# A change to a kernel

A Trainium2 kernel in Tile. Each change is traced through the code before it is run; then its result is given, and at the end why.

## The inputs

From the reference program:

~~~python
D_MODEL = 1024
BATCH = 1
SEQ = 256
DEPTH = 2
N_A = DEPTH // 2
N_B = DEPTH - N_A
CONV_W = 3
N_HEADS = 8
HEAD_DIM = D_MODEL // N_HEADS
BLOCK = 256
TOPK = 3
Q_CHUNK = 32
ROT_DIM = HEAD_DIM // 4
ROPE_THETA = 500000.0
MEM_LEN = 256
MEM_HEADS = 4
MEM_HEAD_DIM = D_MODEL // MEM_HEADS
D_FF = ((8 * D_MODEL + 3 * 256 - 1) // (3 * 256)) * 256
EPS = 1e-6
kernel_name = "yoco_shortconv_moba_hybrid"
_drawn_inputs = setup_inputs
def setup_inputs(seed: int = 0) -> dict:
    key = jax.random.key(seed)
    ks = jax.random.split(key, 24)
    f32 = jnp.float32
    def w(k, shape, fan_in):
        return jax.random.normal(k, shape, f32) * (fan_in ** -0.5)
    def gain(k, shape):
        return 1.0 + 0.02 * jax.random.normal(k, shape, f32)
    x = jax.random.normal(ks[0], (BATCH, SEQ, D_MODEL), f32)
    mem = jax.random.normal(ks[1], (BATCH, MEM_LEN, D_MODEL), f32)
    offset = jax.random.randint(ks[2], (BATCH, 1), 0, 8192, dtype=jnp.int32)
    positions = offset + jnp.arange(SEQ, dtype=jnp.int32)[None, :]
    return {
        "x": x,
        "mem": mem,
        "positions": positions,
        "norm_mix": gain(ks[3], (DEPTH, D_MODEL)),
        "norm_mem": gain(ks[4], (DEPTH, D_MODEL)),
        "norm_memkv": gain(ks[5], (DEPTH, D_MODEL)),
        "norm_ffn": gain(ks[6], (DEPTH, D_MODEL)),
        "norm_final": gain(ks[7], (D_MODEL,)),
        "conv_w_in": w(ks[8], (N_A, D_MODEL, 3 * D_MODEL), D_MODEL),
        "conv_w": w(ks[9], (N_A, CONV_W, D_MODEL), CONV_W),
        "conv_w_out": w(ks[10], (N_A, D_MODEL, D_MODEL), D_MODEL),
        "kv_norm": gain(ks[11], (D_MODEL,)),
        "w_kv": w(ks[12], (D_MODEL, 2 * D_MODEL), D_MODEL),
        "moba_w_q": w(ks[13], (N_B, D_MODEL, D_MODEL), D_MODEL),
        "moba_w_o": w(ks[14], (N_B, D_MODEL, D_MODEL), D_MODEL),
        "mem_w_q": w(ks[15], (DEPTH, D_MODEL, D_MODEL), D_MODEL),
        "mem_w_kv": w(ks[16], (DEPTH, D_MODEL, 2 * D_MODEL), D_MODEL),
        "mem_w_o": w(ks[17], (DEPTH, D_MODEL, D_MODEL), D_MODEL),
        "ffn_w_gu": w(ks[18], (DEPTH, D_MODEL, 2 * D_FF), D_MODEL),
        "ffn_w_down": w(ks[19], (DEPTH, D_FF, D_MODEL), D_FF),
    }
def setup_inputs(seed=0):
    import zlib
    import numpy as np
    out = dict(_drawn_inputs(seed))
    spreads = {}
    factors = {'norm_mem': 8.0, 'norm_memkv': 8.0, 'norm_ffn': 3.506, 'norm_final': 2.867, 'kv_norm': 8.0}
    for name, (base, spread) in spreads.items():
        noise = np.random.default_rng([zlib.crc32(name.encode()), seed]).standard_normal(out[name].shape)
        drawn = base * np.exp(spread * noise) if base else spread * noise
        out[name] = __import__('jax').numpy.asarray(drawn.astype(out[name].dtype))
    for name, factor in factors.items():
        out[name] = (out[name] * factor).astype(out[name].dtype)
    return out
~~~

## The kernel

This version passes the check below. Parts that the changes do not touch are left out, as marked.

~~~python
import math
from contextlib import ExitStack
import numpy as np
import concourse.bass as bass
import concourse.tile as tile
from concourse import mybir
from concourse._compat import with_exitstack
from concourse.masks import make_identity
F32 = mybir.dt.float32
F32R = mybir.dt.float32r
BF16 = mybir.dt.bfloat16
I32 = mybir.dt.int32
AF = mybir.ActivationFunctionType
OP = mybir.AluOpType
AX = mybir.AxisListType
P = 128
D = 1024
KD = D // P
T = 256
NH = 8
MH = 4
ROT = 32
HR = ROT // 2
DFF = 2816
NP = DFF // 256
EPS = 1e-6
MASKED = -1e30
LAG = 3
# ... lines 29 to 34 stand in the diff
AMPLE = 4
BANKWISE = 5
class Clock:
    COST = {"act": (50, 0.875), "dve": (67, 1.04), "pool": (460, 0.0)}
    def __init__(self):
        self.free = dict(pe=1300.0, act=0.0, dve=0.0, pool=0.0, dma=0.0)
        self.writes = {}
        self.last = 0.0
        self.table = None
    @property
    def now(self):
# ... lines 46 to 51 left out
    def ready(self, ap):
        name, a, b = self.span(ap)
        return max((t for c, d, t in self.writes.get(name, ()) if c <= b and a <= d), default=0.0)
# ... lines 55 to 58 left out
        self.free[engine] = start + ns
# ... lines 60 to 64 left out
class Timed:
    def __init__(self, clock, name, engine):
        self.clock, self.name, self.engine = clock, name, engine
# ... lines 68 to 84 left out
    def __init__(self, clock, **free):
        self.clock = clock
        self.open = []
        self.free = free
        self.feed = None
    def start(self, gen):
        item = [0.0, gen, False, False, False]
        self.open.append(item)
        self.step(item, self.clock.last)
        return item
# ... lines 95 to 117 left out
    def finish(self, item):
        while not item[2]:
            self.step(item)
            if not item[2] and item[4]:
                self.others(item)
    def hold(self, kind):
        while not self.free[kind]:
            yield 0
        self.free[kind] -= 1
    def grab(self, kind):
        while not self.free[kind]:
            self.others()
        self.free[kind] -= 1
    def give(self, kind):
        self.free[kind] += 1
class Feed:
    def __init__(self, clock, items, load, high, low):
        self.clock, self.items, self.load, self.high, self.low = clock, items, load, high, low
        self.loaded = self.highs = self.lows = self.taken = self.freed = 0
        self.raw, self.ready = {}, {}
        self.hooks = {}
# ... lines 139 to 149 left out
        self.ready[n] = self.high(self.items[n], self.raw[n])
# ... lines 151 to 156 left out
    def pump(self, soon):
        if soon and self.lows - self.taken >= AMPLE:
            return
        now, free = self.clock.now, self.clock.free
# ... lines 161 to 170 left out
    def take(self, name):
        n = self.taken
        assert self.items[n]["name"] == name, (name, self.items[n]["name"])
        self.taken += 1
        while self.highs <= n:
            self.next_high()
        while self.lows <= n:
            self.next_low()
        return self.ready.pop(n)
    def free(self, n=1):
        self.freed += n
class Act:
    def __init__(self, side, units):
        self.side, self.units, self.jobs = side, units, {}
    def parts(self, k, c=slice(None)):
# ... lines 186 to 193 stand in the diff
def yoco_kernel(
    ctx: ExitStack,
    tc: tile.TileContext,
    x, mem, positions, norm_mix, norm_mem, norm_memkv, norm_ffn, norm_final,
    conv_w_in, conv_w, conv_w_out, kv_norm, w_kv, moba_w_q, moba_w_o,
    mem_w_q, mem_w_kv, mem_w_o, ffn_w_gu, ffn_w_down, out,
):
    nc = tc.nc
    inv_freq = [float(np.float32(500000.0 ** (-2.0 * i / ROT))) for i in range(HR)]
# ... lines 203 to 212 stand in the diff
    ps_tp = ctx.enter_context(tc.tile_pool(name="ps_tp", bufs=2, space=bass.MemoryType.PSUM))
    ctx.enter_context(tc.manual_schedule())
# ... lines 215 to 221 stand in the diff
        return ps_gu.tile([P, 2, T], F32, tag="gu", name=name)
# ... lines 223 to 228 stand in the diff
    def unit_f32(name, shape):
        return acts.tile(shape, F32, tag="unit", name=name)
    def tok(h):
        return slice(h * P, (h + 1) * P)
    def bank(b):
        return slice(b * 512, (b + 1) * 512)
    def mm(o, l, r, start, stop, ns):
        nc.tensor.matmul(o, l, r, start=start, stop=stop)
        clock.note("pe", ns, [o], [l, r], 200)
    def transpose(o, i):
        nc.tensor.transpose(o, i, ident[:i.shape[0], :i.shape[0]])
        clock.note("pe", 109, [o], [i], 200)
    def mm3(o, a, b, start, stop):
        ns = 0.4167 * math.prod(b[0].shape[1:]) + 2
        mm(o, a[0], b[1], start, False, ns)
        side.poll()
        mm(o, a[1], b[0], False, False, ns)
        side.poll()
        mm(o, a[0], b[0], False, stop, ns)
# ... lines 248 to 251 left out
    def row_plan(name, w, c0, gain=None, pieces=1):
        return [dict(name=f"{name}_{k}", src=w[k * P:(k + 1) * P, c0:c0 + D], a=1, b=D,
                     gain=None if gain is None else (gain, k), pieces=pieces if k < 2 else 1) for k in range(KD)]
    def col_plan(name, w, c0):
        return [dict(name=f"{name}_{g}", src=w[g * 512:(g + 1) * 512, c0:c0 + T], a=4, b=T, gain=None, pieces=1)
                for g in range(2)]
    def load_chunk(it):
        raw = raws.tile([P, it["a"], it["b"]], F32, tag="raw", name=f"raw_{it['name']}")
        src = it["src"].rearrange("(a p) n -> p a n", p=P)
# ... lines 261 to 270 left out
    def split_high(it, raw):
        hi = wts.tile([P, it["a"], it["b"]], F32R, tag="hi", name=f"hi_{it['name']}")
        lo = wts.tile([P, it["a"], it["b"]], F32R, tag="lo", name=f"lo_{it['name']}")
# ... lines 274 to 284 left out
                vector.scalar_tensor_tensor(lo[:, :, c], raw[:, :, c], gain_col(*it["gain"]), hi[:, :, c],
                                            op0=OP.mult, op1=OP.subtract)
    def ffn_steps():
        steps, n = [], 0
        for jp in range(NP):
# ... lines 290 to 294 left out
    def ffn_plan(l):
        steps, last = ffn_steps()
        plan = []
        for kind, jp in steps + [("down", jp) for jp in last]:
            if kind == "gu":
                plan += col_plan(f"wg{l}_{jp}", ffn_w_gu[l], jp * T)
                plan += col_plan(f"wu{l}_{jp}", ffn_w_gu[l], DFF + jp * T)
            else:
                for k in (2 * jp, 2 * jp + 1):
# ... lines 304 to 319 stand in the diff
        mm3(acc, act.parts(k, tok(h)), [r[:, 0, bank(b)] for r in w], start, stop)
        side.poll()
    def mm_cols(acc, act, w, j):
        for k in range(KD):
            act.need(k)
            x_both = act.units[k // 4][:, k % 4].rearrange("p r t -> p (r t)")
            hi, lo = (r[:, k % 4, j * P:(j + 1) * P] for r in w[k // 4])
            mm(acc.rearrange("p r t -> p (r t)"), hi, x_both, k == 0, False, 0.4167 * 2 * T + 2)
            side.poll()
            mm(acc[:, 0, :], lo, act.parts(k)[0], False, k == KD - 1, 0.4167 * T + 2)
            side.poll()
    def col_sum(acc, t):
        scalar.copy(t, acc[:, 1, :])
# ... lines 333 to 367 stand in the diff
        scalar.activation(junk[:, :src.shape[1]], src, AF.Square, accum_out=ss[:, b:b + 1])
    def rstd_from(ss, rs):
        part = small.tile([P, 1], F32, tag="msp", name="msp")
        vector.tensor_scalar(part, ss[:, 0:1], 1.0 / D, EPS, op0=OP.mult, op1=OP.add)
        ms = small.tile([P, 1], F32, tag="ms", name="ms")
        vector.tensor_scalar(ms, ss[:, 1:2], 1.0 / D, part, op0=OP.mult, op1=OP.add)
        pool.tensor_tensor(rs, ms, neg_half, op=OP.pow)
    def load_gain(vec, name):
        g = gains.tile([P, D], F32, tag="gain", name=name)
        nc.sync.dma_start(g, bass.AP(tensor=vec.tensor, offset=vec.offset, ap=[[0, P], [1, D]]))
        return g
    def keep(dst, acc, scale, b):
        if b == 0:
            scalar.activation(dst, acc, AF.Copy, scale=scale)
        else:
            vector.tensor_scalar(dst, acc, scale, None, op0=OP.mult)
# ... lines 384 to 389 left out
    m_rs = const.tile([P, 2], F32, name="m_rs")
# ... lines 391 to 393 left out
    def gain_col(name, k):
        t, i = GAINS[name]
        return g_cols[:, t, i * KD + k:i * KD + k + 1]
# ... lines 397 to 405 left out
        at = 0
# ... lines 407 to 418 left out
    mT0 = new_act("mT0")
# ... lines 420 to 424 left out
        for _ in range(n):
            transpose(warm[:, :P], ident)
    warm_up(10)
    def cols_from_rows(t, rows):
        pt = tp_tile("pt_g")
        transpose(pt[:, 0, :rows.shape[0]], rows)
        vector.tensor_copy(g_cols[:, t, :rows.shape[0]], pt[:, 0, :rows.shape[0]])
    def start_transpose(i):
        h, g = divmod(i, 2)
        pt = tp_tile("pt_m")
        for j in range(4):
            transpose(pt[:, j, :], (m0, m1)[h][g][:, j * P:(j + 1) * P])
        return pt
    def start_split(i, pt):
        h, g = divmod(i, 2)
        u = mT0.units[g]
        split(u[:, :, 0, tok(h)], u[:, :, 1, tok(h)], pt)
# ... lines 442 to 447 stand in the diff
    feed.split_next()
    warm_up(6)
    def turn_rest():
        for i in (1, 3):
            while clock.ready(m0[1] if i == 1 else m1[1]) > clock.now:
                yield 100
            yield from turn_parts((m0, m1)[i // 2][1], mT0, i // 2, 1)
    rest_job = side.start(turn_rest())
    for h in range(2):
        mT0.add_job(h, 1, rest_job)
    def mem_rstd(ms, h):
# ... lines 459 to 461 left out
        yield
        rstd_from(ss, m_rs[:, h:h + 1])
    def start_rstd():
        yield 9000
# ... lines 466 to 471 stand in the diff
        for h in range(2):
            diag = small.tile([P, P], F32, tag="diag", name="diag", bufs=1)
            vector.tensor_scalar(diag, ident, m_rs[:, h:h + 1], None, op0=OP.mult)
            yield
            mm(pb[:, h, :], ones, diag, True, True, 218)
            yield
        vector.tensor_copy(m_rsb, pb[:, :2, :].rearrange("p a b -> p (a b)"))
# ... lines 479 to 490 stand in the diff
            u, j0 = kT.units[b // 2], 2 * (b % 2)
# ... lines 492 to 497 stand in the diff
            x = mT.parts(k)
            for a, b in passes:
                mm(acc, w[a][:, 0, j * P:(j + 1) * P], x[b], k == a == b == 0 and j % 2 == 0,
                   k == KD - 1 and a == 1 and j % 2 == 1, 0.4167 * T + 2)
                side.poll()
        for k in range(KD - 2):
# ... lines 504 to 511 left out
            for j in range(KD):
                if j == KD - 1:
                    feed.free()
                step(k, w, j)
        ws = [feed.take(f"{name}_{k}") for k in (KD - 2, KD - 1)]
        for b in range(4):
# ... lines 518 to 530 stand in the diff
        if b == 0:
            stats[h] = small.tile([P, 2], F32, tag="ss", name="ss")
        square_half(x_sb[:, h, bank(b)], stats[h], b)
        if b == 1:
            yield
            rstd[h] = small.tile([P, 1], F32, tag="rs", name="rs")
# ... lines 537 to 551 stand in the diff
        def __init__(self, name, vec):
            self.act = None
            self.name, self.vec = name, vec
        def fill(self, h, b):
            if self.act is None:
                self.act = new_act(self.name)
                self.gain = load_gain(self.vec, f"g_{self.name}")
            if b == 0:
                self.first = side.start(self.square_first(h))
            else:
                job = side.start(self.run(h, self.first))
                for g in range(2):
                    self.act.add_job(h, g, job)
        def square_first(self, h):
            yield
            yield from squares(h, 0)
        def run(self, h, first):
            yield
            side.finish(first)
# ... lines 571 to 583 stand in the diff
            vector.tensor_add(xs, xs, acc)
            into.fill(h, b)
        return done
    in_mix = Normed("mix0", norm_mix[0])
    cs = const.tile([P, 2, 2, ROT], F32, name="cs")
    causal = const.tile([P, P], F32, name="causal")
    cw = const.tile([P, 3 * KD], F32, name="cw")
    def tables():
# ... lines 592 to 598 left out
        cw_rows = load_rows(3 * KD, [conv_w[0]], "cw_rows")
        pos_i = const.tile([P, 2], I32, name="pos_i")
        with nc.allow_non_contiguous_dma(reason="256 positions"):
            nc.sync.dma_start(pos_i, positions[0].rearrange("(h p) -> p h", p=P))
        yield 12000
        yield from side.hold("tp")
# ... lines 605 to 610 stand in the diff
        side.give("tp")
        yield 25000
        pos_f = const.tile([P, 2], F32, name="pos_f")
        vector.tensor_copy(pos_f, pos_i)
# ... lines 615 to 636 left out
            scalar.activation(cs[:, :, 1, i * HR:(i + 1) * HR], ang, AF.Sin)
            scalar.activation(cs[:, :, 0, i * HR:(i + 1) * HR], cosang, AF.Sin)
        yield
    def start_x():
# ... lines 641 to 656 stand in the diff
            yield from col_sum(acc, c)
            side.give("gu")
        def conv(j, acc, pieces, jobs):
            z, u = pieces
            yield from col_sum(acc, u)
            side.give("gu")
# ... lines 663 to 684 left out
        for jp in range(4):
            wc, wu, wb = ([feed.take(f"{name}_{jp}_{g}") for g in range(2)] for name in ("wc", "wu", "wb"))
            for jj in range(2):
                j = 2 * jp + jj
                pieces = [feat.tile([P, T], F32, tag=f"f{i}", name=f"conv{i}") for i in range(2)]
                jobs = []
                for i, w in enumerate((wc, wu)):
# ... lines 692 to 696 left out
                    jobs.append(side.start(gate_sum(cu, pieces[i]) if i == 0 else conv(j, cu, pieces, jobs)))
                pb = acc_tile("pb").rearrange("p (r t) -> p r t", r=2)
                mm_cols(pb, act, wb, jj)
                if jj:
                    feed.free(2)
                job = side.start(out_gate(j, pb, pieces, jobs))
# ... lines 703 to 718 stand in the diff
        vector.reciprocal(ri, sums)
# ... lines 720 to 765 stand in the diff
        def unit_of(j):
            if j // 4 == len(guT.units):
                guT.units.append(acts.tile([P, 4, 2, T], F32R, tag="unit", name=f"guT{l}_{j // 4}"))
            return guT.units[j // 4], j % 4
        def gu_w(jp):
            return [[feed.take(f"{name}{l}_{jp}_{g}") for g in range(2)] for name in ("wg", "wu")]
# ... lines 772 to 779 left out
        def gate_up_rows(jp, w, h):
            side.grab("gu")
            gu = gu_tile("gu")
# ... lines 783 to 788 left out
            u, j0 = unit_of(2 * jp)
            def turn():
                sg = silu(gu[:, 0, :])
                yield
                gg = times(sg, gu[:, 1, :])
                side.give("gu")
                yield
                yield from side.hold("tp")
                pt = tp_tile("pt_g")
                for i in range(2):
                    transpose(pt[:, i, :], gg[:, i * P:(i + 1) * P])
                yield
                yield from split_steps(u[:, j0:j0 + 2, 0, tok(h)], u[:, j0:j0 + 2, 1, tok(h)], pt[:, :2, :])
            guT.add_job(h, jp // 2, side.start(turn()))
        def gate_up(jp):
            w = gu_w(jp)
            for jj in range(2):
                u, j = unit_of(2 * jp + jj)
                pieces = [feat.tile([P, T], F32, tag=f"f{i}", name=f"gu_sb{i}") for i in range(2)]
# ... lines 808 to 810 left out
                    gu = gu_tile("gu")
# ... lines 812 to 838 left out
        def down(jp, w, h, b, acc=None, c=(0, 512), first=0, end=NP - 1):
# ... lines 840 to 852 left out
        accs = [[acc_tile(f"ff{l}_{h}_{b}") for b in range(2)] for h in range(2)]
        steps, last = ffn_steps()
        for kind, jp in steps[ROW_PAIRS:]:
# ... lines 856 to 865 left out
        for h in range(2):
            for b in range(2):
# ... lines 868 to 879 left out
                else:
# ... lines 881 to 884 left out
                    done(h, b, accs[h][b])
    def moba(src, into):
        act = src.act
        kT = unit_f32("kT", [P, NH, T])
        v_sb = unit_f32("v_sb", [P, 2, D])
        qT = unit_f32("qT1", [P, NH, T])
# ... lines 891 to 902 stand in the diff
                vector.tensor_add(v[:, :, HR:ROT], t[:, 0, :, HR:], t[:, 1, :, :HR])
                yield
                yield from side.hold("tp")
# ... lines 906 to 911 stand in the diff
                    vector.tensor_copy(d, pt)
                else:
# ... lines 914 to 920 stand in the diff
            for hh in range(h + 1):
                for key in "qk":
                    side.finish(turning[key, hh, hp // 2])
            yield from side.hold("gu")
            s = gu_tile("s1")
            for i in range(2):
                n = 2 * hp + i
                mm(s[:, i, :m], qT[:, n, tok(h)], kT[:, n, :m], True, True, 218 * (h + 1))
# ... lines 929 to 981 stand in the diff
            fin["gain"] = load_gain(norm_final, "g_final")
        g = fin["gain"]
        cols = slice(b * 512 + c[0], b * 512 + c[1])
        end = cols.stop == D
        xs = x_sb[:, h, cols]
# ... lines 987 to 996 left out
        if end:
            rs = small.tile([P, 1], F32, tag="rs", name="rs")
            pool.tensor_tensor(rs, ms, neg_half, op=OP.pow)
            y0 = fin["y"]
            scalar.activation(y0, y0, AF.Copy, scale=rs)
            nc.scalar.dma_start(out[0, tok(h), bank(0)], y0)
# ... lines 1003 to 1016 stand in the diff
        "mem_w_q", "mem_w_kv", "mem_w_o", "ffn_w_gu", "ffn_w_down"]
def kernel(**inputs):
    import concourse.bacc as bacc
    from concourse.bass_utils import run_bass_kernel_spmd
    nc = bacc.Bacc("TRN2", target_bir_lowering=False, num_devices=1, dynamic_dma_scratch_size=1024)
    arrays, args = {}, []
    for name in _INS:
        a = np.ascontiguousarray(inputs[name])
        arrays[f"in_{name}_dram"] = a
        args.append(nc.dram_tensor(f"in_{name}_dram", a.shape, mybir.dt.from_np(a.dtype), kind="ExternalInput").ap())
    args.append(nc.dram_tensor("out_dram", (1, T, D), F32, kind="ExternalOutput").ap())
# ... lines 1028 to 1031 left out
~~~

## The check

Each version is built for the chip and then run in the instruction-level simulator with its race detector on. The run must end, and the outputs must be finite and agree with the reference within bounds. A version can fail by a data race, a semaphore race, a deadlock, NaN or inf, wrong values, a read of memory that it has not written, or a refusal by the build. The simulator fills memory that was never written with NaN and refuses most reads of bytes that still belong to an earlier tile. Tile gives a tile its slot at its first write; tiles of one tag take their slots in the order in which the code first writes them, while other ready work may be reordered; a deadlock over slots is found when the kernel is built. The race detector takes semaphore waits and drains, with what follows from them, as order. Queue order serves between TensorE's matmuls and transposes, except in the row-tile case below; on another engine it does not order a compute instruction's write after an earlier compute instruction's read, whatever the distance. It also counts as data races, when nothing orders them, two engines on one PSUM bank and 32-partition quadrant, reads included; two matmuls from different row tiles of one tiling mode into one bank and quadrant; and two Pool instructions in which different Q7 cores both read or both write the same 16 partitions, the cores being counted from each operand's start partition. A wait on an engine's compute instruction covers its earlier compute instructions. Most reads of SBUF or PSUM bytes last written under another tensor's name are refused, padding included.

## Change 1, to the kernel above

~~~diff
--- before.py
+++ after.py
@@ -29,6 +29,8 @@
 ROW_PAIRS = 2
 RAWS = 5
 WBUFS = 10
+HALVES = 8
+PAIRS = 4
 SLACK = 100
 COLD = 4700
 HOLD = 300
@@ -186,8 +188,9 @@
         return [self.units[k // 4][:, k % 4, r, c] for r in range(2)]
     def need(self, k, halves=(0, 1)):
         for h in halves:
-            for job in self.jobs.pop((h, k // 4), ()):
-                self.side.finish(job)
+            for key in ((h, k // 4), (h, ("head", k // 2))):
+                for job in self.jobs.pop(key, ()):
+                    self.side.finish(job)
     def add_job(self, h, g, job):
         self.jobs.setdefault((h, g), []).append(job)
 @with_exitstack
@@ -203,10 +206,11 @@
     const = ctx.enter_context(tc.tile_pool(name="const", bufs=1))
     raws = ctx.enter_context(tc.tile_pool(name="raws", bufs=RAWS))
     wts = ctx.enter_context(tc.tile_pool(name="wts", bufs=WBUFS))
-    acts = ctx.enter_context(tc.tile_pool(name="acts", bufs=9))
-    halves = ctx.enter_context(tc.tile_pool(name="halves", bufs=10))
+    acts = ctx.enter_context(tc.tile_pool(name="acts", bufs=8))
+    halves = ctx.enter_context(tc.tile_pool(name="halves", bufs=HALVES))
     gains = ctx.enter_context(tc.tile_pool(name="gains", bufs=1))
     small = ctx.enter_context(tc.tile_pool(name="small", bufs=4))
+    pairs = ctx.enter_context(tc.tile_pool(name="pairs", bufs=PAIRS))
     feat = ctx.enter_context(tc.tile_pool(name="feat", bufs=2))
     ps_acc = ctx.enter_context(tc.tile_pool(name="ps_acc", bufs=4, space=bass.MemoryType.PSUM))
     ps_gu = ctx.enter_context(tc.tile_pool(name="ps_gu", bufs=2, space=bass.MemoryType.PSUM))
@@ -215,7 +219,7 @@
     clock = Clock()
     vector, scalar, pool = (Timed(clock, n, e) for n, e in
                             (("dve", nc.vector), ("act", nc.scalar), ("pool", nc.gpsimd)))
-    side = Side(clock, tp=2, gu=2)
+    side = Side(clock, tp=2, gu=2, half=HALVES, pair=PAIRS)
     def acc_tile(name):
         return ps_acc.tile([P, 512], F32, tag="acc", name=name)
     def gu_tile(name):
@@ -223,6 +227,9 @@
     def tp_tile(name):
         return ps_tp.tile([P, 4, P], F32, tag="tp", name=name)
     def half_tile(name, shape=(P, 512)):
+        side.grab("half")
+        return held_half(name, shape)
+    def held_half(name, shape=(P, 512)):
         return halves.tile(list(shape), F32, tag="half", name=name)
     def new_act(name):
         return Act(side, [acts.tile([P, 4, 2, T], F32R, tag="unit", name=f"{name}_{g}") for g in range(2)])
@@ -304,16 +311,18 @@
                     plan.append(dict(name=f"wd{l}_{k}", src=ffn_w_down[l][k * P:(k + 1) * P, :], a=1, b=D,
                                      gain=None, pieces=1))
         return plan
-    plan = row_plan("memk0", mem_w_kv[0], 0, "memkv0", pieces=2) + row_plan("memv0", mem_w_kv[0], D, "memkv0")
+    def q_plan(l):
+        return [it for jp in range(4) for it in col_plan(f"mq{l}_{jp}", mem_w_q[l], jp * T)]
+    plan = row_plan("memk0", mem_w_kv[0], 0, "memkv0", pieces=2)
     for jp in range(4):
         for i, name in ((1, "wc"), (2, "wu"), (0, "wb")):
             plan += col_plan(f"{name}_{jp}", conv_w_in[0], i * D + jp * T)
-    plan += row_plan("cout", conv_w_out[0], 0)
-    plan += row_plan("mq0", mem_w_q[0], 0, "mem0") + row_plan("mo0", mem_w_o[0], 0) + ffn_plan(0)
+    plan += row_plan("cout", conv_w_out[0], 0) + row_plan("memv0", mem_w_kv[0], D, "memkv0")
+    plan += q_plan(0) + row_plan("mo0", mem_w_o[0], 0) + ffn_plan(0)
     plan += row_plan("k1", w_kv, 0, "kv") + row_plan("q1", moba_w_q[0], 0, "mix1") + row_plan("v1", w_kv, D, "kv")
-    plan += row_plan("memv1", mem_w_kv[1], D, "memkv1") + row_plan("memk1", mem_w_kv[1], 0, "memkv1")
-    plan += row_plan("o1", moba_w_o[0], 0)
-    plan += row_plan("mq1", mem_w_q[1], 0, "mem1") + row_plan("mo1", mem_w_o[1], 0) + ffn_plan(1)
+    plan += row_plan("memk1", mem_w_kv[1], 0, "memkv1") + row_plan("o1", moba_w_o[0], 0)
+    plan += row_plan("memv1", mem_w_kv[1], D, "memkv1")
+    plan += q_plan(1) + row_plan("mo1", mem_w_o[1], 0) + ffn_plan(1)
     feed = side.feed = Feed(clock, plan, load_chunk, split_high, split_low)
     def mm_rows(acc, act, k, h, w, b, start, stop):
         act.need(k, (h,))
@@ -333,35 +342,47 @@
         yield
         vector.tensor_add(t, t, acc[:, 0, :])
         yield
-    def proj_rows(act, name, done, between=None):
-        chunks = {}
-        for h in range(2):
-            accs = [acc_tile(f"acc_{name}_{h}_{b}") for b in range(2)]
-            steps = [(k, b) for k in range(KD) for b in range(2)]
-            if h == 1:
-                steps.sort(key=lambda kb: (0, kb[0], kb[1]) if kb[0] < BANKWISE else (1, kb[1], kb[0]))
-            for k, b in steps:
-                if between is not None and (h, k, b) == between[0]:
-                    between[1]()
-                if k not in chunks:
-                    chunks[k] = feed.take(f"{name}_{k}")
-                if h == 1 and b == 1:
-                    feed.free()
-                mm_rows(accs[b], act, k, h, chunks[k], b, k == 0, k == KD - 1)
-                if k == KD - 1:
-                    done(h, b, accs[b])
-    def turn_parts(src, dst, h, g):
+    STRAIGHT = [(0, k, b) for k in range(KD) for b in range(2)] + \
+        [(1, k, b) for k in range(BANKWISE) for b in range(2)] + \
+        [(1, k, b) for b in range(2) for k in range(BANKWISE, KD)]
+    LATE = [(0, k, b) for k in range(6) for b in range(2)] + [(1, k, b) for k in range(2) for b in range(2)] + \
+        [(0, k, b) for k in (6, 7) for b in range(2)] + \
+        [(1, k, b) for k in range(2, BANKWISE) for b in range(2)] + \
+        [(1, k, b) for b in range(2) for k in range(BANKWISE, KD)]
+    def proj_rows(act, name, done, order=STRAIGHT):
+        chunks, accs = {}, {}
+        for h, k, b in order:
+            if (h, b) not in accs:
+                accs[h, b] = acc_tile(f"acc_{name}_{h}_{b}")
+            if k not in chunks:
+                chunks[k] = feed.take(f"{name}_{k}")
+            if h == 1 and b == 1:
+                feed.free()
+            mm_rows(accs[h, b], act, k, h, chunks[k], b, k == 0, k == KD - 1)
+            if k == KD - 1:
+                done(h, b, accs[h, b])
+    def turn_parts(src, dst, h, g, gain=None):
         yield from side.hold("tp")
         pt = tp_tile("pt_h")
         for i in range(4):
             transpose(pt[:, i, :], src[:, i * P:(i + 1) * P])
         yield
-        yield from split_steps(dst.units[g][:, :, 0, tok(h)], dst.units[g][:, :, 1, tok(h)], pt)
-    def split_steps(hi, lo, pt):
+        if gain is not None:
+            yield from side.hold("half")
+            t = held_half("xg", (P, 4, P))
+            g0 = gain_col(gain, 4 * g)
+            g4 = bass.AP(tensor=g0.tensor, offset=g0.offset, ap=[g0.ap[0], [1, 4], [0, P]])
+            vector.tensor_mul(t, pt, g4)
+            side.give("tp")
+            yield
+            pt = t
+        yield from split_steps(dst.units[g][:, :, 0, tok(h)], dst.units[g][:, :, 1, tok(h)], pt,
+                               "tp" if gain is None else "half")
+    def split_steps(hi, lo, pt, kind="tp"):
         scalar.copy(hi, pt)
         yield
         vector.tensor_sub(lo, pt, hi)
-        side.give("tp")
+        side.give(kind)
         yield
     def square_half(src, ss, b):
         junk = small.tile([P, 512], BF16, tag="junk", name="junk", bufs=2)
@@ -442,6 +463,7 @@
     pt0 = start_transpose(0)
     cols_ps = acc_tile("cols_ps")
     transpose(cols_ps[:, :16], g_rows0)
+    side.give("half")
     vector.tensor_copy(g_cols[:, 0, :16], cols_ps[:, :16])
     start_split(0, pt0)
     start_split(2, start_transpose(2))
@@ -466,6 +488,9 @@
         yield from mem_rstd(m0, 0)
         yield
         yield from mem_rstd(m1, 1)
+        side.finish(rest_job)
+        for _ in range(4):
+            side.give("half")
         yield 3000
         yield from side.hold("tp")
         pb = tp_tile("pb_rs")
@@ -479,12 +504,9 @@
         side.give("tp")
     rstd_job = side.start(start_rstd())
     def mem_keys(name, mT, ready=None):
-        kT = new_act(name)
+        kT = Act(side, [])
         accs = [acc_tile(f"acc_{name}_{b}") for b in range(4)]
-        def bank_done(b):
-            if ready is not None:
-                side.finish(ready)
-            k_sb = half_tile("k_sb", (P, 2, T))
+        def bank_done(b, k_sb):
             vector.tensor_mul(k_sb, accs[b].rearrange("p (a t) -> p a t", a=2),
                                  m_rsb[:, None, :].to_broadcast([P, 2, T]))
             yield
@@ -492,6 +514,7 @@
             scalar.copy(u[:, j0:j0 + 2, 0, :], k_sb)
             yield
             vector.tensor_sub(u[:, j0:j0 + 2, 1, :], k_sb, u[:, j0:j0 + 2, 0, :])
+            side.give("half")
         def step(k, w, j, passes=((0, 0), (0, 1), (1, 0))):
             acc = accs[j // 2][:, (j % 2) * T:(j % 2 + 1) * T]
             mT.need(k)
@@ -518,13 +541,23 @@
             for i in range(2):
                 for j in (2 * b, 2 * b + 1):
                     step(KD - 2 + i, ws[i], j)
-            kT.add_job(b % 2, b // 2, side.start(bank_done(b)))
+            if ready is not None:
+                side.finish(ready)
+            if b % 2 == 0:
+                kT.units.append(acts.tile([P, 4, 2, T], F32R, tag="unit", name=f"{name}_u{b // 2}"))
+            kT.add_job(b % 2, b // 2, side.start(bank_done(b, half_tile("k_sb", (P, 2, T)))))
         feed.free(2)
         return kT
-    def mem_values(name, mT, between=None):
-        v_sb = unit_f32(name, [P, 2, D])
-        proj_rows(mT, name, lambda h, b, acc: keep(v_sb[:, h, bank(b)], acc, m_rs[:, h:h + 1], b), between)
-        return v_sb
+    def mem_values(name, mT):
+        vs = [acts.tile([P, 2, D], F32R, tag="unit", name=f"{name}_{h}") for h in range(2)]
+        def keep_parts(h, b, acc):
+            hi, lo = (vs[h][:, r, bank(b)] for r in range(2))
+            scalar.activation(hi, acc, AF.Copy, scale=m_rs[:, h:h + 1])
+            yield
+            vector.scalar_tensor_tensor(lo, acc, m_rs[:, h:h + 1], hi, op0=OP.mult, op1=OP.subtract)
+        jobs = []
+        proj_rows(mT, name, lambda h, b, acc: jobs.append(side.start(keep_parts(h, b, acc))))
+        return vs, jobs
     x_sb = const.tile([P, 2, D], F32, name="x_sb")
     stats, rstd = {}, {}
     def squares(h, b):
@@ -537,15 +570,15 @@
             rstd_from(stats[h], rstd[h])
             yield
     class Plain:
-        def __init__(self, name):
+        def __init__(self, name, gain=None):
             self.act = None
-            self.name = name
+            self.name, self.gain = name, gain
         def fill(self, h, b):
             if self.act is None:
                 self.act = new_act(self.name)
             def run():
                 yield
-                yield from turn_parts(x_sb[:, h, bank(b)], self.act, h, b)
+                yield from turn_parts(x_sb[:, h, bank(b)], self.act, h, b, self.gain)
                 yield from squares(h, b)
             self.act.add_job(h, b, side.start(run()))
     class Normed:
@@ -571,13 +604,15 @@
             yield from squares(h, 1)
             hns = []
             for g in range(2):
-                hn = half_tile("hn")
+                yield from side.hold("half")
+                hn = held_half("hn")
                 vector.scalar_tensor_tensor(hn, x_sb[:, h, bank(g)], rstd[h], self.gain[:, bank(g)],
                                                op0=OP.mult, op1=OP.mult)
                 hns.append(hn)
             yield
             for g in range(2):
                 yield from turn_parts(hns[g], self.act, h, g)
+                side.give("half")
     def residual(into):
         def done(h, b, acc):
             xs = x_sb[:, h, bank(b)]
@@ -605,6 +640,8 @@
         pt = tp_tile("pt_c")
         transpose(pt[:, 0, :32], g_rows1)
         transpose(pt[:, 1, :3 * KD], cw_rows)
+        side.give("half")
+        side.give("half")
         yield
         vector.tensor_copy(g_cols[:, 1, :32], pt[:, 0, :32])
         vector.tensor_copy(cw, pt[:, 1, :3 * KD])
@@ -641,16 +678,18 @@
         for h in range(2):
             for b in range(2):
                 load(x_sb[:, h, bank(b)], x[0, tok(h), bank(b)])
-    def norm_x():
-        for h in range(2):
-            for b in range(2):
-                in_mix.fill(h, b)
-                yield 2000
-    feed.hooks[9] = [start_x]
+        def norm_x():
+            while clock.ready(x_sb[:, 0, bank(0)]) > clock.now:
+                yield 200
+            for h in range(2):
+                for b in range(2):
+                    in_mix.fill(h, b)
+                    yield 500
+        x_job.append(side.start(norm_x()))
+    x_job = []
+    feed.hooks[6] = [start_x]
     feed.hooks[12] = [lambda: side.start(tables())]
     memk0 = mem_keys("memk0", mT0, rstd_job)
-    x_job = []
-    memv0 = mem_values("memv0", mT0, ((0, 5, 0), lambda: x_job.append(side.start(norm_x()))))
     def short_conv(act, into):
         yT = new_act("yT")
         def gate_sum(acc, c):
@@ -703,16 +742,20 @@
                 for h in range(2):
                     yT.add_job(h, j // 4, job)
         proj_rows(yT, "cout", residual(into))
-    def softmax(s, scale, p):
+    def softmax(s, p, scale, minus):
         mx = small.tile([P, 2], F32, tag="mx", name="mx")
         vector.tensor_reduce(mx, s, axis=AX.X, op=OP.max)
         nb = small.tile([P, 2], F32, tag="nb", name="nb")
-        vector.tensor_scalar(nb, mx, -scale, None, op0=OP.mult)
+        if isinstance(minus, float):
+            vector.tensor_scalar(nb, mx, minus, None, op0=OP.mult)
+        else:
+            vector.tensor_mul(nb, mx, minus)
         yield
         sums = small.tile([P, 2], F32, tag="sums", name="sums")
         for i in range(2):
-            scalar.activation(p[:, i, :], s[:, i, :], AF.Exp, bias=nb[:, i:i + 1], scale=scale,
-                                 accum_out=sums[:, i:i + 1])
+            scalar.activation(p[:, i, :], s[:, i, :], AF.Exp, bias=nb[:, i:i + 1],
+                              scale=scale if isinstance(scale, float) else scale[:, i:i + 1],
+                              accum_out=sums[:, i:i + 1])
         side.give("gu")
         yield
         ri = small.tile([P, 2], F32, tag="ri", name="ri")
@@ -720,46 +763,79 @@
         for i in range(2):
             vector.tensor_scalar(p[:, i, :], p[:, i, :], ri[:, i:i + 1], None, op0=OP.mult)
         yield
-    def mem_attention(l, kv, src, into):
-        kT, v_sb = kv
+    def mem_attention(l, kT, values, src, into):
+        act = src.act
+        vs, v_jobs = values
         oT = new_act(f"oT_mem{l}")
-        qT = new_act(f"qT_mem{l}")
-        def attend(h, b, acc):
-            q = half_tile("q")
-            keep(q, acc, rstd[h], b)
-            yield
-            yield from turn_parts(q, qT, h, b)
+        sc = small.tile([P, 2, 2], F32, tag="sc", name="sc", bufs=1)
+        def scales():
+            for h in range(2):
+                for i, f in enumerate((1.0 / 16.0, -1.0 / 16.0)):
+                    vector.tensor_scalar(sc[:, i, h:h + 1], rstd[h], f, None, op0=OP.mult)
+            yield
+        def q_part(acc, q, dt):
+            t = feat.tile([P, T], F32, tag=f"f{dt}", name="q_sb")
+            yield from col_sum(acc, t)
+            scalar.copy(q[:, dt, 0, :], t)
+            yield
+            vector.tensor_sub(q[:, dt, 1, :], t, q[:, dt, 0, :])
+            yield
+        def attend(n, q, q_jobs):
+            yield
+            for job in q_jobs:
+                while not job[2]:
+                    yield 0
             yield from side.hold("gu")
             s = gu_tile("s")
-            for i in range(2):
+            for dt in range(2):
+                kT.need(2 * n + dt)
+            for h in range(2):
                 for dt in range(2):
-                    kk = 4 * b + 2 * i + dt
-                    kT.need(kk)
-                    mm3(s[:, i, :], qT.parts(kk, tok(h)), kT.parts(kk), dt == 0, dt == 1)
-            p = half_tile("p", (P, 2, T))
-            yield
-            yield from softmax(s, 1.0 / 16.0, p)
+                    mm3(s[:, h, :], [q[:, dt, r, tok(h)] for r in range(2)], kT.parts(2 * n + dt), dt == 0, dt == 1)
+            side.give("pair")
+            yield
+            yield from side.hold("half")
+            p = held_half("p", (P, 2, T))
+            yield from softmax(s, p, sc[:, 0, :], sc[:, 1, :])
             yield from side.hold("tp")
             pt = tp_tile("pt_p")
-            for i in range(4):
-                transpose(pt[:, i, :], p[:, i // 2, (i % 2) * P:(i % 2 + 1) * P])
-            pT = half_tile("pT", (P, 4, P))
-            yield
-            scalar.copy(pT, pt)
-            side.give("tp")
-            yield
+            for mt in range(2):
+                for h in range(2):
+                    transpose(pt[:, 2 * mt + h, :], p[:, h, mt * P:(mt + 1) * P])
+            side.give("half")
+            yield from side.hold("pair")
+            pT = pairs.tile([P, 2, 2, T], F32R, tag="pair", name="pT")
+            yield
+            yield from split_steps(pT[:, :, 0, :], pT[:, :, 1, :], pt.rearrange("p (m h) t -> p m (h t)", m=2))
+            for job in v_jobs:
+                side.finish(job)
             yield from side.hold("tp")
-            po = tp_tile("po")
-            for i in range(4):
-                kk = 4 * b + i
+            po = tp_tile("po").rearrange("p (d h) t -> p d (h t)", d=2)
+            for dt in range(2):
+                c = slice((2 * n + dt) * P, (2 * n + dt + 1) * P)
                 for mt in range(2):
-                    mm(po[:, i, :], v_sb[:, mt, kk * P:(kk + 1) * P], pT[:, 2 * (i // 2) + mt, :], mt == 0, mt == 1, 218)
-            yield
-            yield from split_steps(oT.units[b][:, :, 0, tok(h)], oT.units[b][:, :, 1, tok(h)], po)
-        def q_done(h, b, acc):
-            oT.add_job(h, b, side.start(attend(h, b, acc)))
-        proj_rows(src.act, f"mq{l}", q_done)
-        proj_rows(oT, f"mo{l}", residual(into))
+                    mm3(po[:, dt, :], [vs[mt][:, r, c] for r in range(2)], [pT[:, mt, r, :] for r in range(2)],
+                        mt == 0, mt == 1)
+            side.give("pair")
+            yield
+            u, j0 = oT.units[n // 2], 2 * (n % 2)
+            yield from split_steps(u[:, j0:j0 + 2, 0, :], u[:, j0:j0 + 2, 1, :], po)
+        for jp in range(4):
+            w = [feed.take(f"mq{l}_{jp}_{g}") for g in range(2)]
+            side.grab("pair")
+            q = pairs.tile([P, 2, 2, T], F32R, tag="pair", name="q")
+            q_jobs = []
+            for dt in range(2):
+                acc = acc_tile("q_acc").rearrange("p (r t) -> p r t", r=2)
+                mm_cols(acc, act, w, dt)
+                if jp == dt == 0:
+                    side.start(scales())
+                q_jobs.append(side.start(q_part(acc, q, dt)))
+            feed.free(2)
+            job = side.start(attend(jp, q, q_jobs))
+            for h in range(2):
+                oT.add_job(h, ("head", jp), job)
+        proj_rows(oT, f"mo{l}", residual(into), LATE)
     def swiglu(l, src, done, fine_end=False):
         act = src.act
         guT = Act(side, [])
@@ -891,12 +967,11 @@
         scale = P ** -0.5
         turning, attending = {}, {}
         def turned(dst, key):
-            def turn(h, b, acc):
-                r = half_tile("r")
+            def turn(h, b, acc, r):
                 scalar.activation(r, acc, AF.Copy, scale=rstd[h])
                 yield
                 v = r.rearrange("p (n d) -> p n d", d=P)
-                t = small.tile([P, 2, 4, ROT], F32, tag="rope", name="rope", bufs=2)
+                t = small.tile([P, 2, 4, ROT], F32, tag="rope", name="rope", bufs=1)
                 for i in range(2):
                     vector.tensor_mul(t[:, i], v[:, :, :ROT], cs[:, h, i:i + 1, :].to_broadcast([P, 4, ROT]))
                 vector.tensor_sub(v[:, :, :HR], t[:, 0, :, :HR], t[:, 1, :, HR:])
@@ -906,6 +981,7 @@
                 pt = tp_tile("pt_r")
                 for i in range(4):
                     transpose(pt[:, i, :], r[:, i * P:(i + 1) * P])
+                side.give("half")
                 yield
                 d = dst[:, 4 * b:4 * b + 4, tok(h)]
                 if b:
@@ -914,7 +990,7 @@
                     scalar.copy(d, pt)
                 side.give("tp")
             def done(h, b, acc):
-                turning[key, h, b] = side.start(turn(h, b, acc))
+                turning[key, h, b] = side.start(turn(h, b, acc, half_tile("r")))
             return done
         def attend(h, hp, oT):
             m = (h + 1) * P
@@ -929,53 +1005,66 @@
             yield
             own = s[:, :, h * P:m]
             vector.tensor_add(own, own, causal[:, None, :].to_broadcast([P, 2, P]))
-            p = half_tile("p1", (P, 2, T))
-            yield from softmax(s[:, :, :m], scale, p[:, :, :m])
+            yield from side.hold("half")
+            p = held_half("p1", (P, 2, T))
+            yield from softmax(s[:, :, :m], p[:, :, :m], scale, -scale)
             yield from side.hold("tp")
             pt = tp_tile("pt1")
             for i in range(2):
                 for kt in range(h + 1):
                     transpose(pt[:, 2 * i + kt, :], p[:, i, kt * P:(kt + 1) * P])
-            pT = half_tile("pT1", (P, 2, 2, P))
+            side.give("half")
+            yield from side.hold("half")
+            pT = held_half("pT1", (P, 2, 2, P))
             yield
             scalar.copy(pT[:, :, :h + 1, :], pt.rearrange("p (i k) t -> p i k t", i=2)[:, :, :h + 1, :])
             side.give("tp")
             yield
+            while any((hh, hp // 2) not in v_jobs for hh in range(h + 1)):
+                yield 200
             yield from side.hold("tp")
             po = tp_tile("po1")
             for i in range(2):
                 n = 2 * hp + i
                 for kt in range(h + 1):
                     mm(po[:, i, :], v_sb[:, kt, n * P:(n + 1) * P], pT[:, i, kt, :], kt == 0, kt == h, 218)
+            side.give("half")
             yield
             u, j0 = oT.units[hp // 2], 2 * (hp % 2)
             yield from split_steps(u[:, j0:j0 + 2, 0, tok(h)], u[:, j0:j0 + 2, 1, tok(h)], po[:, :2, :])
+        proj_rows(act, "k1", turned(kT, "k"))
         m_rows = [load_mem(h) for h in range(2)]
-        proj_rows(act, "k1", turned(kT, "k"))
         proj_rows(act, "q1", turned(qT, "q"))
-        mT1 = new_act("mT1")
-        def turn_mem(h, b):
-            yield 2000 * (2 * h + b)
-            yield from turn_parts(m_rows[h][b], mT1, h, b)
-        for h in range(2):
-            for b in range(2):
-                mT1.add_job(h, b, side.start(turn_mem(h, b)))
-        proj_rows(act, "v1", lambda h, b, acc: keep(v_sb[:, h, bank(b)], acc, rstd[h], b))
+        mT1 = Act(side, [])
+        def mem_bank(g):
+            mT1.units.append(acts.tile([P, 4, 2, T], F32R, tag="unit", name=f"mT1_{g}"))
+            def turn_mem(h):
+                yield 2000 * h
+                yield from turn_parts(m_rows[h][g], mT1, h, g)
+                side.give("half")
+            for h in range(2):
+                mT1.add_job(h, g, side.start(turn_mem(h)))
+        mem_bank(0)
         oT = new_act("oT_moba")
         def attend_all():
-            yield 2000
+            yield 1500
             for h in range(2):
                 for hp in range(4):
                     attending[h, hp] = side.start(attend(h, hp, oT))
                     yield 4000
         every = side.start(attend_all())
-        memv1 = mem_values("memv1", mT1)
+        v_jobs = {}
+        def keep_v(h, b, acc):
+            keep(v_sb[:, h, bank(b)], acc, rstd[h], b)
+            v_jobs[h, b] = True
+        proj_rows(act, "v1", keep_v)
+        mem_bank(1)
+        memk1 = mem_keys("memk1", mT1)
         side.finish(every)
-        memk1 = mem_keys("memk1", mT1)
         for job in attending.values():
             side.finish(job)
         proj_rows(oT, "o1", residual(into))
-        return memk1, memv1
+        return memk1, mT1
     fin = {}
     def finish(h, b, acc, c=(0, 512)):
         if not fin:
@@ -1003,14 +1092,16 @@
             y1 = half_tile("y1")
             vector.scalar_tensor_tensor(y1, x_sb[:, h, bank(1)], rs, g[:, bank(1)], op0=OP.mult, op1=OP.mult)
             nc.sync.dma_start(out[0, tok(h), bank(1)], y1)
-    in_mem0, in_mem1, in_moba = Plain("mem0"), Plain("mem1"), Plain("moba")
+    in_mem0, in_mem1, in_moba = Plain("mem0", "mem0"), Plain("mem1", "mem1"), Plain("moba")
     in_ffn0, in_ffn1 = Normed("ffn0", norm_ffn[0]), Normed("ffn1", norm_ffn[1])
     side.finish(x_job[0])
     short_conv(in_mix.act, in_mem0)
-    mem_attention(0, (memk0, memv0), in_mem0, in_ffn0)
+    memv0 = mem_values("memv0", mT0)
+    mem_attention(0, memk0, memv0, in_mem0, in_ffn0)
     swiglu(0, in_ffn0, residual(in_moba))
-    kv1 = moba(in_moba, in_mem1)
-    mem_attention(1, kv1, in_mem1, in_ffn1)
+    memk1, mT1 = moba(in_moba, in_mem1)
+    memv1 = mem_values("memv1", mT1)
+    mem_attention(1, memk1, memv1, in_mem1, in_ffn1)
     swiglu(1, in_ffn1, finish, fine_end=True)
 _INS = ["x", "mem", "positions", "norm_mix", "norm_mem", "norm_memkv", "norm_ffn", "norm_final",
         "conv_w_in", "conv_w", "conv_w_out", "kv_norm", "w_kv", "moba_w_q", "moba_w_o",
~~~

### Trace

1. Hunks in order.
- Constants `HALVES = 8`, `PAIRS = 4`.
- `Act.need` also pops `(h, ("head", k // 2))`.
- Pools: `acts` 9 to 8 slots of 8 KiB, `halves` 10 to 8 of 2 KiB, new `pairs` of 4 × 4 KiB. `Side` counts `half` and `pair`.
- `half_tile` grabs; `held_half` does not.
- The plan moves memv after cout (layer 0) and after o1 (layer 1). mq becomes column chunks without gain.
- `proj_rows` takes an order, `STRAIGHT` or `LATE`. `turn_parts` takes a gain.
- `side.give("half")` is added for mem rows, gain rows, conv rows, hn, r, p and pT.
- `mem_keys` allocates units late; `mem_values` yields two hi/lo F32R tiles.
- x starts at hook 6; `norm_x` is started inside it.
- `softmax` accepts tile scales; `mem_attention` is rewritten by head.
- moba: rope `bufs=1`, v1 overlaps the attends, `mT1` is built by bank.

2. Plan against takes. Layer 0 takes memk0, then (wc, wu, wb) per jp, cout, memv0, `mq0_{jp}_{g}`, mo0, ffn. Layer 1 takes k1, q1, v1, memk1, o1, memv1, mq1, mo1. Both match the plan, so the assert in `take` holds.

3. `LATE`. It has 12 + 4 + 4 + 6 + 6 = 32 entries, all (h, k, b) once: h=0 has k 0–5 then 6–7; h=1 has k 0–1, 2–4, 5–7. Each group starts at k=0 and stops at k=7. Four accumulators are open at once in four banks (`ps_acc` bufs=4), so no `first_mm` clears another group's bits. Chunks are freed in order 0, 1, 2 and so on at `h == 1 and b == 1`. At most eight chunks are held, against ten slots.

4. Query arithmetic. Gain is now on x: `g4` has ap `[g0.ap[0], [1, 4], [0, P]]`, and columns `i * KD + 4g` to `+3` lie adjacent in `g_cols`. Dim 0 is still the partition step. `pt` is the only PSUM input of that multiply. `mm_cols` gives q transposed, features in partitions and 256 tokens; `q[:, dt, r, tok(h)]` is 128×128 and `kT.parts(2 * n + dt)` is 128×256. The score tile `s[:, h, :]` has tokens in partitions, so the scale `sc[:, 0, h]` = rstd/16 and bias `mx * sc[:, 1]` fit. Since rstd > 0 the max stays the max. Values agree with the old form.

5. Is `rstd[h]` present when `scales()` first runs? It starts after `mm_cols` for jp=0, dt=0, where `act.need(k)` covers k 0–7 and both halves. Those jobs are the `Plain` runs, which end in `squares`, and that writes `rstd`. Closed.

6. Probabilities and output. `pt[:, 2 * mt + h, :]` regrouped `(m h) t -> m (h t)` matches `pT[:, mt, r, :]`. `po[:, dt, :]` is 256 fp32, two groups in one 2 KiB bank. dt=0 finishes before dt=1 sends its start; the Trainium skill's PSUM page says a start clears bits, not data, so the finished sum stands. The same holds for `s` with h=0 then h=1. `oT` unit `n // 2`, rows `2 * (n % 2)`, is feature block 2n.

7. Does `oT.need(k, (h,))` reach the right job? Jobs are added under `(h, ("head", jp))`; k=6 pops head 3. For moba's `oT` no jobs are registered, but `side.finish(job)` over `attending` comes before o1. Closed.

8. Can `pair` deadlock? Each head holds one pair at a time: q until its scores, then pT until po. Four heads and `PAIRS = 4` mean `side.hold("pair")`, even while holding `tp`, is always met.

9. Can `half` deadlock or leak? Memory rows: four taken, four given after `side.finish(rest_job)`, when both squares and transposes are issued. g_rows0: one and one. Tables: two gives after the transposes. Each hn, r, p, pT, xg and k_sb has one give after its last read is issued. In moba's attend `give("half")` is followed at once by `hold("half")` with no yield between, so it cannot wait while keeping `tp`. With four memory rows and two table rows held, two remain for hn in `Normed.run`; the two runs could hold one each, but the mem rows are returned by `start_rstd`, which needs no half. The final y tiles are not given in the printed lines; two per h make four, under eight. The helpers `silu` and `times` are left out.

10. Units, 8 slots.
- After memk0: mT0 2, k 2, mix 2, yT 2 = 8. At cout: mem0 replaces mix, whose reads are all issued.
- memv0: yT gone, v 2, total 8. oT takes mT0's place: 8. ffn0 takes mem0's.
- swiglu: 22 feature blocks make 6 units, plus 2 of ffn = 8. in_moba takes ffn's.
- moba: act 2, kT, v, qT, mT1_0, oT 2 = 8. `mem_bank(1)` comes after v1, when act is free: 7.
- memk1 writes two more: 9 if kT, qT and v are all still live.

11. Follow that ninth. The second unit is first written when b=2, near the end of memk1. Attends start at 1500 + 4000 steps, the last near 29.5 µs. v1 is 32 × 3 × 215 ns = 20.6 µs and memk1 64 × 3 × 109 ns = 20.9 µs, so b=2 falls near 38–40 µs. By then all eight score products, the last readers of kT and qT, should be issued, which frees two slots. This rests on the clock model rather than on a finish (`side.finish(every)` is after memk1), but with about 9 µs of margin.

12. `cw` before use. `hooks[12]` starts `tables`, which yields 12000 before writing `cw`; memv0's 20 µs no longer stands before `short_conv`. Could a conv job read `cw` first? Item 12 loads before memk0's last chunk is used, and `cw` is written some 12 µs after that. memk0's 21 µs of matmuls plus cold start end near 27–30 µs, and the first conv sum follows two `mm_cols` of about 2.6 µs each. The lines of conv that use `cw` are left out, so no wait can be seen. The margin is small; the printed lines show no failure.

13. moba's v. `while any((hh, hp // 2) not in v_jobs ...)` keeps po from being issued before `keep` has written `v_sb`. v1 itself needs no half, gu or tp, so it proceeds while attends wait.

14. Space. Change: +16384 (pairs) − 8192 − 4096 − 1024 (rope) + a few bytes for sc = about +3 KiB. Printed pools come to about 219 KiB before (raws 20, wts 80, acts 72, halves 20, gains 4, feat 6, const and small about 17), so about 222 of 224 KiB less the 1 KiB scratch asked for. Some const tiles are left out, so the total cannot be closed; the printed sum fits.

15. Operand rules. The Pool engine gets no new PSUM operand; `keep_parts` reads one PSUM input with hi in SBUF; the Trainium skill's VectorE page on pointer scalars allows the `[P, 1]` scales. rope `bufs=1`: mul, sub and add stand without a yield, so no second tile opens between them.

16. Weighing. No certain fault is found. The riskiest accesses are the ninth unit in memk1, closed by the score reads about 9 µs earlier, and `cw` in conv, only closed by timing. SBUF space is a smaller doubt. The forecast is a pass.

Verdict before the run: it passes the check (chance of passing: 66 in 100).

### Result

The version passed the check.

## Why change 1 passed

A near version deadlocked:

~~~text
DeadlockException: Deadlock detected!
Tile raw_memk1_7_4712 (needed by I-4713, InstDMACopy from kernel.py::251) is waiting for a slot of tag 'raw' of pool 'raws' (bufs=5); all of that tag's slots are held by raw_memk1_2_4436, raw_memk1_3_4448, raw_memk1_4_4545, raw_memk1_5_4612, raw_memk1_6_4621.
Tile oT_moba_1_4485 (needed by I-4691, InstTensorCopy from kernel.py::82) is waiting for a slot of tag 'unit' of pool 'acts' (bufs=8); all of that tag's slots are held by kT_4062, mT1_0_4482, mT1_1_4483, moba_0_3953, moba_1_3954, oT_moba_0_4484, qT1_4064, v_sb_4063.
If the tiles on a line above must be live at the same time, raise bufs= for their tag or give some of them another tag.
[cut]
~~~

From that version to this one (the hunks that bear on the fault; 23 others are left out):

~~~diff
--- before.py
+++ after.py
@@ -1004,17 +1029,21 @@
                 for kt in range(h + 1):
                     mm(po[:, i, :], v_sb[:, kt, n * P:(n + 1) * P], pT[:, i, kt, :], kt == 0, kt == h, 218)
+            side.give("half")
             yield
             u, j0 = oT.units[hp // 2], 2 * (hp % 2)
             yield from split_steps(u[:, j0:j0 + 2, 0, tok(h)], u[:, j0:j0 + 2, 1, tok(h)], po[:, :2, :])
+        proj_rows(act, "k1", turned(kT, "k"))
         m_rows = [load_mem(h) for h in range(2)]
-        proj_rows(act, "k1", turned(kT, "k"))
         proj_rows(act, "q1", turned(qT, "q"))
-        mT1 = new_act("mT1")
-        def turn_mem(h, b):
-            yield 2000 * (2 * h + b)
-            yield from turn_parts(m_rows[h][b], mT1, h, b)
-        for h in range(2):
-            for b in range(2):
-                mT1.add_job(h, b, side.start(turn_mem(h, b)))
+        mT1 = Act(side, [])
+        def mem_bank(g):
+            mT1.units.append(acts.tile([P, 4, 2, T], F32R, tag="unit", name=f"mT1_{g}"))
+            def turn_mem(h):
+                yield 2000 * h
+                yield from turn_parts(m_rows[h][g], mT1, h, g)
+                side.give("half")
+            for h in range(2):
+                mT1.add_job(h, g, side.start(turn_mem(h)))
+        mem_bank(0)
         oT = new_act("oT_moba")
         def attend_all():
@@ -1030,4 +1059,5 @@
             v_jobs[h, b] = True
         proj_rows(act, "v1", keep_v)
+        mem_bank(1)
         memk1 = mem_keys("memk1", mT1)
         side.finish(every)
~~~

The tight place is tag `unit` of pool `acts` while v1 runs, with `bufs=8`. In the near version `mT1 = new_act("mT1")` and the loop over both `h` and `b` started all four `turn_mem` jobs before v1. Both mT1 units could be written while v1 still read the moba units: moba_0, moba_1, kT, qT1, v_sb, mT1_0, mT1_1 and oT_moba_0 make eight. The message lists exactly these, with oT_moba_1 waiting.

That write needs only v of early rows, so an attend can reach it before v1's last reads of moba. Likely the stalled copy kept `tp` tiles from release, and transposes or products ahead of v1's remaining matmuls on TensorE waited for them. The raw_memk1_7 line is likely a consequence, its splits queued behind; the message, as far as it is printed, names no full cycle.

Here `mem_bank(0)` writes one mT1 unit, and `mem_bank(1)` stands after `proj_rows(act, "v1", keep_v)`. Up to v1's end the tag needs moba 2, kT, qT1, v_sb, mT1_0 and oT 2, which is eight. By the order of first writes, mT1_1 comes after v1's reads are in the program, and takes a moba slot. The rule, from the message and Tile: a slot is taken at first write, and a ninth must wait for a release, which deadlocks when that release itself waits behind the ninth tile's write.

On a chip. No chip run of this version is shown, and a pass in the simulator leaves that open.

The trace in hindsight. The forecast was right. Step 10 decided it: its "mT1_0, oT 2 = 8" and "when act is free: 7" recount correctly against `mem_bank`. It did not ask what an earlier second mT1 unit would do, and step 16 ranked the ninth unit of memk1 first instead. Step 11 rests on the clock model, step 12 on left-out lines of conv, and steps 9 and 14 on partly unseen code. The pass settles, for the simulator, that memk1's later unit found a slot, that `cw` was written in time and that space suffices.

To carry over. When a change overlaps phases that share one slot tag, count live tiles at each first write, and check that a tile prepared early for a later phase does not take the slot the running phase's output needs.
